# A change to a kernel

A Trainium2 kernel in Tile for eight cores. Each change is traced through the code before it is run; then its result is given, and at the end why.

## The inputs

From the reference program:

~~~python
D_MODEL = 2048
BATCH = 1
SEQ = 256
DEPTH = 1
POOL_WIDTH = D_MODEL // 2
POOL_WINDOWS = (2, 4, 8, 16)
POOL_GROUP = POOL_WIDTH // len(POOL_WINDOWS)
LRU_WIDTH = D_MODEL // 2
LRU_HEADS = 8
LRU_HEAD_DIM = LRU_WIDTH // LRU_HEADS
CONV_WIDTH = 4
LRU_C = 8.0
MIX_WIDTH = POOL_WIDTH + LRU_WIDTH
IN_PROJ_WIDTH = POOL_WIDTH + 2 * LRU_WIDTH
PEER_HEADS = 8
PEER_N_KEYS = 128
PEER_N_EXPERTS = PEER_N_KEYS * PEER_N_KEYS
PEER_D_KEY = 256
PEER_HALF = PEER_D_KEY // 2
PEER_TOPK = 16
PEER_CHUNK = 128
EPS = 1e-6
kernel_name = "hybrid_pool_rglru_peer_block"
_drawn_inputs = setup_float32
def setup_float32(seed: int = 0) -> dict:
    key = jax.random.key(0)
    ks = jax.random.split(key, 24)
    L = DEPTH
    f32 = jnp.float32
    def nrm(k, shape, scale):
        return jax.random.normal(k, shape, f32) * scale
    a0 = jax.random.uniform(ks[12], (L, LRU_WIDTH), f32, 0.9, 0.999) ** (1.0 / LRU_C)
    lru_lambda = jnp.log(a0) - jnp.log1p(-a0)
    return {
        "x": nrm(ks[0], (BATCH, SEQ, D_MODEL), 1.0),
        "norm1_g": 1.0 + nrm(ks[1], (L, D_MODEL), 0.02),
        "w_in": nrm(ks[2], (L, D_MODEL, IN_PROJ_WIDTH), D_MODEL ** -0.5),
        "pool_w": nrm(ks[3], (L, len(POOL_WINDOWS), POOL_GROUP, POOL_GROUP), POOL_GROUP ** -0.5),
        "pool_b": nrm(ks[4], (L, len(POOL_WINDOWS), POOL_GROUP), 0.01),
        "pool_scale": 1.0 + nrm(ks[5], (L, POOL_WIDTH), 0.02),
        "conv_w": nrm(ks[6], (L, CONV_WIDTH, LRU_WIDTH), CONV_WIDTH ** -0.5),
        "conv_b": nrm(ks[7], (L, LRU_WIDTH), 0.01),
        "gate_a_w": nrm(ks[8], (L, LRU_HEADS, LRU_HEAD_DIM, LRU_HEAD_DIM), LRU_HEAD_DIM ** -0.5),
        "gate_a_b": nrm(ks[9], (L, LRU_HEADS, LRU_HEAD_DIM), 0.01),
        "gate_x_w": nrm(ks[10], (L, LRU_HEADS, LRU_HEAD_DIM, LRU_HEAD_DIM), LRU_HEAD_DIM ** -0.5),
        "gate_x_b": nrm(ks[11], (L, LRU_HEADS, LRU_HEAD_DIM), 0.01),
        "lru_lambda": lru_lambda,
        "w_out": nrm(ks[13], (L, MIX_WIDTH, D_MODEL), MIX_WIDTH ** -0.5),
        "norm2_g": 1.0 + nrm(ks[14], (L, D_MODEL), 0.02),
        "peer_wq": nrm(ks[15], (L, D_MODEL, PEER_HEADS * PEER_D_KEY), D_MODEL ** -0.5),
        "peer_keys1": nrm(ks[16], (L, PEER_HEADS, PEER_N_KEYS, PEER_HALF), PEER_HALF ** -0.5),
        "peer_keys2": nrm(ks[17], (L, PEER_HEADS, PEER_N_KEYS, PEER_HALF), PEER_HALF ** -0.5),
        "peer_u": nrm(ks[18], (L, PEER_N_EXPERTS, D_MODEL), D_MODEL ** -0.5),
        "peer_v": nrm(ks[19], (L, PEER_N_EXPERTS, D_MODEL), PEER_HEADS ** -0.5),
        "norm_f_g": 1.0 + nrm(ks[20], (D_MODEL,), 0.02),
    }
def setup_float32(seed=0):
    import zlib
    import numpy as np
    out = dict(_drawn_inputs(seed))
    spreads = {}
    factors = {'pool_b': 4.14,
     'pool_scale': 2.853,
     'gate_a_b': 64.0,
     'gate_x_b': 64.0,
     'norm_f_g': 8.265,
     'conv_b': 4.642,
     'norm2_g': 4.314}
    for name, (base, spread) in spreads.items():
        noise = np.random.default_rng([zlib.crc32(name.encode()), seed]).standard_normal(out[name].shape)
        drawn = base * np.exp(spread * noise) if base else spread * noise
        out[name] = __import__('jax').numpy.asarray(drawn.astype(out[name].dtype))
    for name, factor in factors.items():
        out[name] = (out[name] * factor).astype(out[name].dtype)
    return out
def setup_inputs():
    return {k: jnp.asarray(v).astype(jnp.bfloat16) for k, v in setup_float32(0).items()}
~~~

## The kernel

This version passes the check below.

~~~python
import concourse.bass as bass
from concourse import mybir
BF = mybir.dt.bfloat16
F32 = mybir.dt.float32
U16 = mybir.dt.uint16
U32 = mybir.dt.uint32
ALU = mybir.AluOpType
ACTF = mybir.ActivationFunctionType
AX = mybir.AxisListType
RANK = ("core_a", "core_b", "hbm")
GROUPS = [list(range(8))]
EPS = 1e-6
NEG = -3.0e38
def input_shard_spec():
    return {
        "pool_w": (None, ("core_a", "core_b"), None, "hbm"),
        "pool_b": (None, ("core_a", "core_b"), "hbm"),
        "pool_scale": (None, RANK),
        "conv_w": (None, None, RANK),
        "conv_b": (None, RANK),
        "gate_a_w": (None, RANK, None, None),
        "gate_a_b": (None, RANK, None),
        "gate_x_w": (None, RANK, None, None),
        "gate_x_b": (None, RANK, None),
        "lru_lambda": (None, RANK),
        "w_out": (None, None, RANK),
        "peer_wq": (None, None, RANK),
        "peer_keys1": (None, RANK, None, None),
        "peer_keys2": (None, RANK, None, None),
        "peer_u": (None, RANK, None),
    }
def allgather(tc, out, in_, pattern, sizes=None, stream=None):
    from concourse.kernels.custom_comms import mesh
    mesh.tile_mesh_einops_device(
        tc, out, in_, repeat=pattern, sizes=sizes, replica_groups=GROUPS, stream=stream
    )
def alltoall(tc, out, in_, pattern, sizes=None, stream=None):
    from concourse.kernels.custom_comms import mesh
    mesh.tile_mesh_einops_device(
        tc, out, in_, rearrange=pattern, sizes=sizes, replica_groups=GROUPS, stream=stream
    )
def kernel(tc, ins, outs):
    nc = tc.nc
    ET = mybir.EngineType
    with (
        tc.tile_pool(name="sb", bufs=1) as sb,
        tc.tile_pool(name="ps", bufs=1, space=bass.MemoryType.PSUM) as ps,
    ):
        pid = nc.partition_id()
        with tc.manual_schedule(engines={ET.PE, ET.Activation, ET.DVE, ET.Pool, ET.SP}):
            body(tc, nc, sb, ps, pid, ins, outs)
def body(tc, nc, sb, ps, pid, ins, outs):
    V, S, T, G = nc.vector, nc.scalar, nc.tensor, nc.gpsimd
    def tile(shape, dt, name, tag=None, bufs=None):
        return sb.tile(shape, dt, name=name, tag=tag or name, bufs=bufs)
    def ps_t(shape, dt, name):
        return ps.tile(shape, dt, name=name, tag="T", bufs=2)
    def ps_m(shape, dt, name):
        return ps.tile(shape, dt, name=name, tag="M", bufs=2)
    def ps_a(shape, dt, name):
        return ps.tile(shape, dt, name=name, tag="A", bufs=4)
    def after(inst, mark):
        tc.add_manual_dep(inst, mark.name,
                          mybir.DependencyInfo(mybir.DependencyClass.Sync, mybir.DependencyReason.DATA),
                          reason="paced load")
    marks = tile([128, 4], F32, "marks")
    x_d = ins["x"][0]
    x = tile([128, 2, 2048], BF, "x", "slotX")
    for a in range(2):
        nc.sync.dma_start(out=x[:, a], in_=x_d[a * 128 : (a + 1) * 128, :])
    pr1 = tile([16, 128], BF, "pr1")
    pr2 = tile([10, 128], BF, "pr2")
    pr3 = tile([32, 128], BF, "pr3")
    S.dma_start(out=pr1[:], in_=ins["norm1_g"][0].rearrange("(k p) -> k p", p=128))
    S.dma_start(out=pr2[0:4], in_=ins["conv_w"][0])
    S.dma_start(out=pr2[4:5], in_=ins["conv_b"][:, :])
    S.dma_start(out=pr2[7:8], in_=ins["lru_lambda"][:, :])
    idf = tile([128, 128], F32, "idf")
    idb = tile([128, 128], BF, "idb")
    G.memset(idf[:], 0.0)
    G.affine_select(out=idf[:], in_=idf[:], compare_op=ALU.not_equal, fill=1.0, base=0,
                    pattern=[[-1, 128]], channel_multiplier=1)
    V.tensor_copy(out=idb[:], in_=idf[:])
    wtab = tile([128, 8], F32, "wtab")
    for g in range(4):
        G.memset(wtab[:, 2 * g : 2 * g + 2], float(2 << g))
    wcol = tile([128, 1], F32, "wcol")
    L = tile([128, 13, 256], F32, "L", "slotL")
    val, pm = L[:, 9:11], L[:, 11:13]
    tpos, P = tile([128, 17], F32, "tpos"), tile([128, 2, 256], BF, "P")
    G.iota(tpos[:], pattern=[[1, 17]], base=1, channel_multiplier=0, allow_small_or_imprecise_dtypes=True)
    G.tensor_copy(out=wcol[:], in_=wtab[:, bass.ds(pid, 1)])
    G.iota(val, pattern=[[-128, 2], [1, 256]], base=0, channel_multiplier=-1, allow_small_or_imprecise_dtypes=True)
    V.tensor_scalar(out=tpos[:], in0=tpos[:], scalar1=wcol[:], scalar2=None, op0=ALU.min)
    V.reciprocal(out=tpos[:], in_=tpos[:])
    rw = tpos[:, 16:17]
    V.tensor_scalar(out=tpos[:, 0:16], in0=tpos[:, 0:16], scalar1=wcol[:], scalar2=None, op0=ALU.mult)
    G.dma_start(out=pr2[5:6], in_=ins["gate_a_b"][0])
    G.dma_start(out=pr2[6:7], in_=ins["gate_x_b"][0])
    G.dma_start(out=pr2[8:9], in_=ins["pool_b"][0])
    G.dma_start(out=pr2[9:10], in_=ins["pool_scale"][:, :])
    wis = [tile([128, 8, 512], BF, f"wi{kh}", f"slotB{kh}") for kh in range(2)]
    wi_d = ins["w_in"][0].rearrange("(k p) c -> p k c", p=128)
    gw = tile([128, 2, 128], BF, "gw")
    pw = tile([128, 2, 128], BF, "pw")
    def load_wi(c0, c1, off):
        for kh in range(2):
            nc.sync.dma_start(out=wis[kh][:, :, c0:c1], in_=wi_d[:, kh * 8 : kh * 8 + 8, off])
    load_wi(256, 384, bass.ds(pid * 128 + 1024, 128))
    nc.sync.dma_start(out=gw[:, 0], in_=ins["gate_a_w"][0, 0])
    nc.sync.dma_start(out=gw[:, 1], in_=ins["gate_x_w"][0, 0])
    load_wi(0, 256, bass.ds((pid // 2) * 256, 256))
    nc.sync.dma_start(out=pw[:], in_=ins["pool_w"][0, 0].rearrange("(i p) j -> p i j", p=128))
    load_wi(384, 512, bass.ds(pid * 128 + 2048, 128))
    u_d = ins["peer_u"][0]
    u_st = {}
    def load_u(j, mark=None):
        jp, i = divmod(j, 2)
        if i == 0:
            tag = {3: "slotB0", 4: "slotB1"}.get(jp, "slotU")
            u_st[jp] = tile([128, 2, 2048], BF, f"u{jp}", tag, 3 if tag == "slotU" else None)
        d = nc.sync.dma_start(out=u_st[jp][:, i], in_=u_d[j * 128 : (j + 1) * 128, :])
        if mark is not None:
            after(d.ins, mark)
    load_u(0)
    load_u(1)
    wo = tile([128, 16, 256], BF, "wo", "slotO")
    nc.sync.dma_start(out=wo[:], in_=ins["w_out"][0].rearrange("(k p) c -> p k c", p=128))
    x_own = tile([128, 2, 256], BF, "x_own")
    nc.sync.dma_start(
        out=x_own[:], in_=x_d.rearrange("(a p) d -> p a d", p=128)[:, :, bass.ds(pid * 256, 256)]
    )
    nc.sync.dma_start(out=pr3[0:16], in_=ins["norm2_g"][0].rearrange("(k p) -> k p", p=128))
    nc.sync.dma_start(out=pr3[16:32], in_=ins["norm_f_g"][:].rearrange("(k p) -> k p", p=128))
    def warm(n, name):
        w = ps_m([128, 128], F32, name)
        for _ in range(n):
            T.matmul(w[:], lhsT=idb[:], rhs=idb[:], start=True, stop=True)
    pc = tile([128, 64], F32, "pc")
    g1c, g2c, gfc = pc[:, 0:16], pc[:, 32:48], pc[:, 48:64]
    cw = [pc[:, 16 + i : 17 + i] for i in range(4)]
    cb, gab, gxb, lam, pb, psc = (pc[:, 20 + i : 21 + i] for i in range(6))
    warm(18, "w0")
    p1 = ps_m([128, 16], BF, "p1")
    T.transpose(p1[:], pr1[:], idb[0:16, 0:16])
    V.tensor_copy(out=g1c, in_=p1[:])
    xg = tile([128, 16, 256], BF, "xg", "slotH", 1)
    ss = tile([128, 2], F32, "ss")
    r1 = tile([128, 2], F32, "r1")
    junk = tile([128, 2, 2048], BF, "junk", "slotO2")
    col = tile([128, 12], F32, "col")
    ab, ey, w1, lw, dd, ls = (col[:, i : i + 1] for i in range(6))
    p2 = ps_m([128, 10], BF, "p2")
    for a in range(2):
        S.activation(out=junk[:, a], in_=x[:, a], func=ACTF.Square, accum_out=ss[:, a : a + 1])
    for a in range(2):
        for h in range(2):
            tp = ps_t([128, 8, 128], BF, f"xT{a}{h}")
            for i in range(8):
                k = h * 8 + i
                T.transpose(tp[:, i], x[:, a, k * 128 : (k + 1) * 128], idb[:])
            V.tensor_tensor(out=xg[:, h * 8 : h * 8 + 8, a * 128 : (a + 1) * 128], in0=tp[:],
                            in1=g1c[:, h * 8 : h * 8 + 8].unsqueeze(2).to_broadcast([128, 8, 128]), op=ALU.mult)
    V.tensor_scalar(out=r1[:], in0=ss[:], scalar1=1.0 / 2048, scalar2=EPS, op0=ALU.mult, op1=ALU.add)
    T.transpose(p2[:], pr2[:], idb[0:10, 0:10])
    warm(4, "w1")
    nhalf = tile([128, 2], F32, "nhalf")
    G.memset(nhalf[:], -0.5)
    onesf = tile([128, 128], F32, "onesf")
    G.memset(onesf[:], 1.0)
    onesb = tile([128, 128], BF, "onesb")
    G.memset(onesb[:], 1.0)
    epsc = tile([128, 1], F32, "epsc")
    G.memset(epsc[:], EPS)
    def rstd(out, ss_ap):
        S.activation(out=out, in_=ss_ap, func=ACTF.Sqrt, scale=1.0 / 2048, bias=epsc[:])
        V.reciprocal(out=out, in_=out)
    pn = L[:, 7:9]
    G.tensor_scalar(out=pm, in0=val, scalar1=wcol[:], scalar2=rw, op0=ALU.is_lt, op1=ALU.mult)
    G.tensor_scalar(out=pn, in0=val, scalar1=0.0, scalar2=None, op0=ALU.is_ge)
    G.tensor_tensor(out=pm, in0=pm, in1=pn, op=ALU.mult)
    G.tensor_tensor(out=pm[:, 0, 0:16], in0=pm[:, 0, 0:16], in1=tpos[:, 0:16], op=ALU.mult)
    G.tensor_tensor(out=r1[:], in0=r1[:], in1=nhalf[:], op=ALU.pow)
    G.tensor_scalar(out=pn, in0=val, scalar1=0.0, scalar2=-1.0, op0=ALU.is_equal, op1=ALU.mult)
    G.tensor_tensor(out=P[:], in0=pm, in1=pn, op=ALU.add)
    V.tensor_copy(out=pc[:, 16:26], in_=p2[:])
    V.tensor_scalar(out=ab, in0=lam, scalar1=-1.0, scalar2=None, op0=ALU.mult)
    V.tensor_tensor(out=ab, in0=ab, in1=lam, op=ALU.min)
    S.activation(out=ey, in_=ab, func=ACTF.Exp)
    dgs = []
    for a in range(2):
        dg = tile([128, 128], F32, f"dg{a}")
        V.tensor_scalar(out=dg[:], in0=idf[:], scalar1=r1[:, a : a + 1], scalar2=None, op0=ALU.mult)
        dgs.append(dg)
    V.tensor_scalar(out=w1, in0=ey, scalar1=1.0, scalar2=None, op0=ALU.add)
    lru_ps = ps_a([128, 256], F32, "lru_ps")
    rb_ps = ps_m([128, 256], F32, "rb_ps")
    def lru_mm(kh):
        for k in range(kh * 8, kh * 8 + 8):
            T.matmul(lru_ps[:], lhsT=wis[kh][:, k % 8, 256:384], rhs=xg[:, k], start=k == 0, stop=k == 15)
    lru_mm(0)
    for a in range(2):
        T.matmul(rb_ps[:, a * 128 : (a + 1) * 128], lhsT=onesf[:], rhs=dgs[a][:], start=True, stop=True)
    lru_mm(1)
    rb1 = tile([128, 256], F32, "rb1")
    S.copy(out=rb1[:], in_=rb_ps[:])
    S.activation(out=lw, in_=w1, func=ACTF.Ln)
    S.activation(out=col[:, 10:11], in_=w1, func=ACTF.Tanh)
    up_ps = [ps_a([128, 256], F32, f"up_ps{a}") for a in range(2)]
    def pool_mm(kh):
        for k in range(kh * 8, kh * 8 + 8):
            for a in range(2):
                T.matmul(up_ps[a][:], lhsT=xg[:, k, a * 128 : (a + 1) * 128], rhs=wis[kh][:, k % 8, 0:256],
                         start=k == 0, stop=k == 15)
    xpad = tile([128, 3 + 256], F32, "xpad")
    V.memset(xpad[:, 0:3], 0.0)
    xc, ta, tx, aa, tn, a2, hs, gg = (L[:, i] for i in range(8))
    V.tensor_tensor(out=xpad[:, 3:], in0=lru_ps[:], in1=rb1[:], op=ALU.mult)
    V.tensor_scalar(out=xc, in0=xpad[:, 0:256], scalar1=cw[0], scalar2=cb, op0=ALU.mult, op1=ALU.add)
    for k in range(1, 4):
        V.scalar_tensor_tensor(out=xc, in0=xpad[:, k : k + 256], scalar=cw[k], in1=xc, op0=ALU.mult, op1=ALU.add)
    xcb = tile([128, 256], BF, "xcb")
    S.copy(out=xcb[:], in_=xc)
    V.tensor_scalar(out=dd, in0=w1, scalar1=-1.0, scalar2=1e-30, op0=ALU.add, op1=ALU.add)
    V.reciprocal(out=dd, in_=dd)
    V.scalar_tensor_tensor(out=lw, in0=lw, scalar=1e-30, in1=dd, op0=ALU.add, op1=ALU.mult)
    V.tensor_tensor(out=lw, in0=lw, in1=ey, op=ALU.mult)
    V.tensor_scalar(out=ls, in0=lam, scalar1=0.0, scalar2=None, op0=ALU.min)
    V.tensor_tensor(out=ls, in0=ls, in1=lw, op=ALU.subtract)
    ls4, nls4, hga, hgx = (col[:, 6 + i : 7 + i] for i in range(4))
    V.tensor_scalar(out=hga, in0=gab, scalar1=0.5, scalar2=None, op0=ALU.mult)
    V.tensor_scalar(out=hgx, in0=gxb, scalar1=0.5, scalar2=None, op0=ALU.mult)
    V.tensor_scalar(out=ls4, in0=ls, scalar1=4.0, scalar2=None, op0=ALU.mult)
    V.tensor_scalar(out=nls4, in0=ls, scalar1=-4.0, scalar2=None, op0=ALU.mult)
    pool_mm(0)
    ga_ps = ps_m([128, 256], F32, "ga_ps")
    T.matmul(ga_ps[:], lhsT=gw[:, 0], rhs=xcb[:], start=True, stop=True)
    gx_ps = ps_m([128, 256], F32, "gx_ps")
    T.matmul(gx_ps[:], lhsT=gw[:, 1], rhs=xcb[:], start=True, stop=True)
    pool_mm(1)
    S.activation(out=ta, in_=ga_ps[:], func=ACTF.Tanh, scale=0.5, bias=hga)
    S.activation(out=aa, in_=ta, func=ACTF.Exp, scale=ls4, bias=ls4)
    S.activation(out=tn, in_=ta, func=ACTF.Tanh, scale=nls4, bias=nls4)
    S.activation(out=tx, in_=gx_ps[:], func=ACTF.Tanh, scale=0.5, bias=hgx)
    V.tensor_tensor(out=a2, in0=aa, in1=aa, op=ALU.mult)
    V.scalar_tensor_tensor(out=tn, in0=a2, scalar=1.0, in1=tn, op0=ALU.add, op1=ALU.mult)
    S.activation(out=tn, in_=tn, func=ACTF.Sqrt)
    us = tile([128, 2, 256], BF, "us")
    for a in range(2):
        V.tensor_scalar(out=us[:, a], in0=up_ps[a][:], scalar1=r1[:, a : a + 1], scalar2=None, op0=ALU.mult)
    V.scalar_tensor_tensor(out=tx, in0=tx, scalar=1.0, in1=xc, op0=ALU.add, op1=ALU.mult)
    gat_ps = ps_a([128, 256], F32, "gat_ps")
    def gate_mm(kh):
        for k in range(kh * 8, kh * 8 + 8):
            T.matmul(gat_ps[:], lhsT=wis[kh][:, k % 8, 384:512], rhs=xg[:, k], start=k == 0, stop=k == 15)
    gate_mm(0)
    dps = ps_m([128, 2, 256], F32, "dps")
    for i in range(2):
        for a in range(2):
            T.matmul(dps[:, i], lhsT=us[:, a, i * 128 : (i + 1) * 128], rhs=P[:, a], start=a == 0, stop=a == 1)
    gate_mm(1)
    dT = tile([128, 2, 256], BF, "dT")
    S.copy(out=dT[:], in_=dps[:])
    S.activation(out=col[:, 10:11], in_=col[:, 10:11], func=ACTF.Gelu_apprx_tanh)
    yp_ps = ps_m([128, 256], F32, "yp_ps")
    for i in range(2):
        T.matmul(yp_ps[:], lhsT=pw[:, i], rhs=dT[:, i], start=i == 0, stop=i == 1)
    V.scalar_tensor_tensor(out=tx, in0=tx, scalar=0.5, in1=tn, op0=ALU.mult, op1=ALU.mult)
    V.tensor_tensor_scan(out=hs, data0=aa, data1=tx, initial=0.0, op0=ALU.mult, op1=ALU.add)
    V.tensor_tensor(out=gg, in0=gat_ps[:], in1=rb1[:], op=ALU.mult)
    S.activation(out=gg, in_=gg, func=ACTF.Gelu_apprx_tanh)
    yp = tile([128, 256], BF, "yp")
    V.tensor_scalar(out=yp[:], in0=yp_ps[:], scalar1=pb, scalar2=psc, op0=ALU.add, op1=ALU.mult)
    yl = tile([128, 256], BF, "yl")
    V.tensor_tensor(out=yl[:], in0=gg, in1=hs, op=ALU.mult)
    yall = tile([128, 2, 8, 256], BF, "yall", "slotX")
    allgather(tc, yall[:, 0], yp[:], "R p f -> S p R f", stream="yp")
    allgather(tc, yall[:, 1], yl[:], "R p f -> S p R f", stream="yl")
    m = G.memset(marks[:, 0:1], 0.0)
    wq = tile([128, 16, 256], BF, "wq", "slotQ")
    keys = tile([128, 2, 128], BF, "keys")
    d = nc.sync.dma_start(out=wq[:], in_=ins["peer_wq"][0].rearrange("(k p) c -> p k c", p=128))
    after(d.ins, m.ins)
    nc.sync.dma_start(out=keys[:, 0], in_=ins["peer_keys1"][0, 0])
    nc.sync.dma_start(out=keys[:, 1], in_=ins["peer_keys2"][0, 0])
    iota128 = tile([128, 128], BF, "iota128")
    G.iota(iota128[:], pattern=[[1, 128]], base=0, channel_multiplier=0, allow_small_or_imprecise_dtypes=True)
    iotaE = tile([128, 128], BF, "iotaE")
    G.iota(iotaE[:], pattern=[[8, 2], [16, 8], [1, 8]], base=0, channel_multiplier=0,
           allow_small_or_imprecise_dtypes=True)
    iotap = tile([128, 1], F32, "iotap")
    G.iota(iotap[:], pattern=[[0, 1]], base=0, channel_multiplier=1, allow_small_or_imprecise_dtypes=True)
    blk = tile([128, 128], F32, "blk")
    G.memset(blk[:], 0.0)
    G.affine_select(out=blk[:], in_=blk[:], compare_op=ALU.is_gt, fill=1.0, base=1 - 16,
                    pattern=[[-16, 8], [0, 16]], channel_multiplier=1)
    G.affine_select(out=blk[:], in_=blk[:], compare_op=ALU.is_ge, fill=0.0, base=0,
                    pattern=[[-16, 8], [0, 16]], channel_multiplier=1)
    p3 = ps_m([128, 32], BF, "p3")
    T.transpose(p3[:], pr3[:], idb[0:32, 0:32])
    V.tensor_copy(out=pc[:, 32:64], in_=p3[:])
    g2own = tile([128, 2], F32, "g2own")
    V.tensor_copy(out=g2own[:], in_=g2c[:, bass.ds(pid * 2, 2)])
    uTs = {}
    def make_uT_half(j, h, eng):
        jp, i2 = divmod(j, 2)
        if i2 == 0 and h == 0:
            uTs[jp] = tile([128, 2, 16, 128], BF, f"uT{jp}", f"slotT{jp}")
        tp = ps_t([128, 8, 128], BF, f"uTp{j}_{h}")
        for i in range(8):
            k = h * 8 + i
            T.transpose(tp[:, i], u_st[jp][:, i2, k * 128 : (k + 1) * 128], idb[:])
        dst = uTs[jp][:, i2, h * 8 : h * 8 + 8]
        if eng == "V":
            V.tensor_copy(out=dst, in_=tp[:])
        else:
            S.copy(out=dst, in_=tp[:])
    def make_uT(j, eng):
        for h in range(2):
            make_uT_half(j, h, eng[h])
    make_uT(0, "VS")
    make_uT(1, "VS")
    h_ps = [ps_a([128, 256], F32, f"h_ps{j}") for j in range(2)]
    for c in range(2):
        for j in range(2):
            for r in range(8):
                T.matmul(h_ps[j][:], lhsT=wo[:, c * 8 + r, j * 128 : (j + 1) * 128], rhs=yall[:, c, r],
                         start=c == 0 and r == 0, stop=c == 1 and r == 7)
            if c == 0:
                for a in range(2):
                    T.matmul(h_ps[j][:, a * 128 : (a + 1) * 128], lhsT=x_own[:, a, j * 128 : (j + 1) * 128],
                             rhs=idb[:], start=False, stop=False)
    hown = tile([128, 2, 256], F32, "hown")
    hpay = tile([128, 2, 256], BF, "hpay")
    for j in range(2):
        V.tensor_scalar(out=hpay[:, j], in0=h_ps[j][:], scalar1=g2own[:, j : j + 1], scalar2=None, op0=ALU.mult)
        S.copy(out=hown[:, j], in_=h_ps[j][:])
    hall = tile([128, 8, 2, 256], BF, "hall", "slotH", 1)
    allgather(tc, hall[:], hpay[:], "R p j f -> S p R j f", stream="h")
    m = G.memset(marks[:, 1:2], 0.0)
    load_u(2, m.ins)
    for j in range(3, 16):
        load_u(j)
    hres = tile([128, 8, 2, 2, 16], F32, "hres")
    def send_hres():
        alltoall(tc, hres[:], hown[:], "R p j (a S t) -> S p R j a t", sizes=dict(a=2, t=16), stream="hr")
    kT_ps = ps_m([128, 2, 128], BF, "kT_ps")
    for i in range(2):
        T.transpose(kT_ps[:, i], keys[:, i], idb[:])
    kT = tile([128, 2, 128], BF, "kT")
    V.tensor_copy(out=kT[:], in_=kT_ps[:])
    warm(24, "w2")
    qT = tile([128, 2, 256], BF, "qT")
    for i in range(2):
        q_ps = ps_a([128, 256], F32, f"q_ps{i}")
        for k in range(16):
            T.matmul(q_ps[:], lhsT=wq[:, k, i * 128 : (i + 1) * 128], rhs=hall[:, k // 2, k % 2],
                     start=k == 0, stop=k == 15)
        S.copy(out=qT[:, i], in_=q_ps[:])
    scs = []
    for a in range(2):
        s_ps = ps_a([128, 2, 128], F32, f"s_ps{a}")
        for i in range(2):
            T.matmul(s_ps[:, i], lhsT=qT[:, i, a * 128 : (a + 1) * 128], rhs=kT[:, i], start=True, stop=True)
        sc = tile([128, 2, 128], F32, f"sc{a}")
        S.copy(out=sc[:], in_=s_ps[:])
        scs.append(sc)
    SSb = tile([128, 2, 2048], BF, "SSb", "slotL")
    SS = SSb[:, 0:1].rearrange("p x (s j a t) -> p x s j a t", s=8, j=8, a=2)
    SS1 = SSb[:, 1].rearrange("p (x s j t) -> p x s j t", x=2, s=8, j=8)
    SR = tile([128, 8, 256], BF, "SR")
    SR1 = tile([128, 2, 8, 128], BF, "SR1")
    sa_ps = {}
    def stage_a(j, part=None, kh=None):
        jp, i2 = divmod(j, 2)
        n0, n1 = (0, 256) if part is None else (part * 128, part * 128 + 128)
        if i2 == 0 and kh != 1:
            sa_ps[jp, part] = ps_a([128, 2, n1 - n0], F32, f"sa{jp}_{part}")
        sa = sa_ps[jp, part][:, i2]
        for k in range(16) if kh is None else range(kh * 8, kh * 8 + 8):
            T.matmul(sa, lhsT=uTs[jp][:, i2, k], rhs=hall[:, k // 2, k % 2, n0:n1], start=k == 0, stop=k == 15)
        if kh == 0:
            return
        if part is None:
            dst = SS[:, 0, :, j].rearrange("p s a t -> p a s t")
            src = sa.rearrange("p (a s t) -> p a s t", a=2, s=8)
        else:
            dst = SS1[:, part, :, j - 8]
            src = sa.rearrange("p (s t) -> p s t", s=8)
        S.copy(out=dst, in_=src)
    def exchange_s(part=None):
        if part is None:
            alltoall(tc, SR[:], SS[:, 0].rearrange("p s j a t -> p s (j a t)"), "R p S f -> S p R f", stream="s")
        else:
            alltoall(tc, SR1[:, part], SS1[:, part].rearrange("p s j t -> p s (j t)"), "R p S f -> S p R f",
                     stream=f"s{part}")
    iota16 = iota128[:, 0:16]
    I3s = []
    def topk(a):
        sc = scs[a]
        v16 = tile([128, 2, 16], F32, f"v16{a}", "v16", 2)
        ix = tile([128, 2, 16], U16, f"ix{a}", "ix", 2)
        for i in range(2):
            tmp = tile([128, 128], F32, f"mr{a}{i}", "mr", 2)
            V.max(out=v16[:, i, 0:8], in_=sc[:, i])
            V.match_replace(out=tmp[:], in_to_replace=v16[:, i, 0:8], in_values=sc[:, i], imm_value=NEG)
            V.max(out=v16[:, i, 8:16], in_=tmp[:])
            V.max_index(out=ix[:, i, 0:8], in_max=v16[:, i, 0:8], in_values=sc[:, i])
            V.max_index(out=ix[:, i, 8:16], in_max=v16[:, i, 8:16], in_values=tmp[:])
        ixb = tile([128, 2, 16], BF, f"ixb{a}", "ixb", 2)
        V.tensor_copy(out=ixb[:], in_=ix[:])
        cand = tile([128, 16, 16], F32, f"cand{a}", "cand", 1)
        V.tensor_tensor(out=cand[:], in0=v16[:, 0].unsqueeze(2).to_broadcast([128, 16, 16]),
                        in1=v16[:, 1].unsqueeze(1).to_broadcast([128, 16, 16]), op=ALU.add)
        tv = tile([128, 16], F32, f"tv{a}", "tv", 2)
        pos = tile([128, 16], U16, f"pos{a}", "pos", 2)
        cf = cand[:].rearrange("p a b -> p (a b)")
        tmp2 = tile([128, 256], F32, f"mc{a}", "mc", 1)
        V.max(out=tv[:, 0:8], in_=cf)
        V.match_replace(out=tmp2[:], in_to_replace=tv[:, 0:8], in_values=cf, imm_value=NEG)
        V.max(out=tv[:, 8:16], in_=tmp2[:])
        V.max_index(out=pos[:, 0:8], in_max=tv[:, 0:8], in_values=cf)
        V.max_index(out=pos[:, 8:16], in_max=tv[:, 8:16], in_values=tmp2[:])
        pab = tile([128, 2, 16], U16, f"pab{a}", "pab", 2)
        V.tensor_scalar(out=pab[:, 0], in0=pos[:], scalar1=4, scalar2=None, op0=ALU.logical_shift_right)
        V.tensor_scalar(out=pab[:, 1], in0=pos[:], scalar1=15, scalar2=None, op0=ALU.bitwise_and)
        pabf = tile([128, 2, 16], BF, f"pabf{a}", "pabf", 2)
        V.tensor_copy(out=pabf[:], in_=pab[:])
        eq = tile([128, 2, 16, 16], BF, f"eq{a}", "eq", 1)
        V.tensor_tensor(out=eq[:], in0=pabf[:].unsqueeze(3).to_broadcast([128, 2, 16, 16]),
                        in1=iota16.unsqueeze(1).unsqueeze(1).to_broadcast([128, 2, 16, 16]), op=ALU.is_equal)
        V.tensor_tensor(out=eq[:], in0=eq[:], in1=ixb[:].unsqueeze(2).to_broadcast([128, 2, 16, 16]), op=ALU.mult)
        I3 = tile([128, 3, 16], F32, f"I3{a}", "I3", 2)
        V.tensor_reduce(out=I3[:, 0:2], in_=eq[:], axis=AX.X, op=ALU.add)
        V.tensor_scalar(out=I3[:, 2], in0=tv[:], scalar1=tv[:, 0:1], scalar2=None, op0=ALU.subtract)
        I3s.append(I3)
    rts = []
    idxu = tile([128, 2, 16], U32, "idxu")
    i2b = tile([128, 2, 16], BF, "i2b")
    i1b = tile([128, 2, 16], BF, "i1b")
    def send_routes(a):
        pt_ps = ps_m([16, 3, 128], F32, f"pt_ps{a}")
        for c in range(3):
            T.transpose(pt_ps[:, c], I3s[a][:, c], idf[:])
        pay = tile([16, 3, 128], F32, f"pay{a}", "pay", 2)
        S.copy(out=pay[:], in_=pt_ps[:])
        rt = tile([128, 3, 16], F32, f"rt{a}")
        alltoall(tc, rt[:], pay[:], "R k c (S t) -> S (R k) c t", sizes=dict(t=16), stream=f"rt{a}")
        rts.append(rt)
    def decode_routes(a):
        rt = rts[a]
        ti = tile([128, 16], F32, f"ti{a}")
        G.tensor_scalar(out=ti[:], in0=rt[:, 0], scalar1=128.0, scalar2=None, op0=ALU.mult)
        G.tensor_tensor(out=ti[:], in0=ti[:], in1=rt[:, 1], op=ALU.add)
        G.tensor_copy(out=idxu[:, a], in_=ti[:])
        G.tensor_copy(out=i2b[:, a], in_=rt[:, 1])
        G.tensor_copy(out=i1b[:, a], in_=rt[:, 0])
    O2 = tile([128, 32, 128], BF, "O2", "slotO2")
    i2f = i2b[:].rearrange("p a t -> p (a t)")
    def one_hots(g):
        bp = ps_m([128, 4, 128], F32, f"bp{g}")
        for i in range(4):
            t = g * 4 + i
            T.matmul(bp[:, i], lhsT=i2f[:, t : t + 1].to_broadcast([128, 128]), rhs=idb[:], start=True, stop=True)
        V.tensor_scalar(out=O2[:, g * 4 : g * 4 + 4], in0=bp[:], scalar1=iotap[:], scalar2=None, op0=ALU.is_equal)
    O1 = tile([128, 2, 16, 128], BF, "O1", "slotB0")
    def one_hots1(a):
        V.tensor_tensor(out=O1[:, a], in0=i1b[:, a].unsqueeze(2).to_broadcast([128, 16, 128]),
                        in1=iotaE[:].unsqueeze(1).to_broadcast([128, 16, 128]), op=ALU.is_equal)
    selh = tile([128, 2, 4, 8], F32, "selh")
    def extract(half, g):
        e_ps = ps_a([128, 8, 64], F32, f"e_ps{half}{g}")
        for i in range(8):
            if half == 0:
                sv = SR[:].rearrange("p c (j t) -> p (c j) t", j=8)[:, :, g * 8 + i]
            else:
                sv = SR1[:, g // 2].rearrange("p c (j t) -> p (c j) t", j=8)[:, :, (g % 2) * 8 + i]
            T.matmul(e_ps[:, i], lhsT=O2[:, g * 8 + i], rhs=sv, start=True, stop=True)
        pr = tile([128, 8, 64], F32, f"pr{half}{g}", "pr", 1)
        V.tensor_tensor(out=pr[:], in0=e_ps[:],
                        in1=O1[:, g // 2, (g % 2) * 8 : (g % 2) * 8 + 8, half * 64 : half * 64 + 64], op=ALU.mult)
        V.tensor_reduce(out=selh[:, half, g], in_=pr[:], axis=AX.X, op=ALU.add)
    v_d = ins["peer_v"][0]
    vslots = ["slotX", "slotO", "slotQ", "slotB1"]
    vslots += [f"slotT{i}" for i in range(4)] + ["slotU"] * 3 + [f"slotT{i}" for i in range(4, 8)] + ["slotX"]
    vts = []
    def gather(n):
        tag = vslots[n]
        vt = tile([128, 2, 2048], BF, f"v{n}", tag, 3 if tag == "slotU" else None)
        for i in range(2):
            a, t = divmod(n * 2 + i, 16)
            G.indirect_dma_start(out=vt[:, i], out_offset=None, in_=v_d,
                                 in_offset=bass.IndirectOffsetOnAxis(ap=idxu[:, a, t : t + 1], axis=0))
        vts.append(vt)
    rb2 = tile([128, 2, 16], F32, "rb2")
    sqh = tile([128, 16, 32], BF, "sqh")
    def norm2_squares():
        S.activation(out=sqh[:], in_=hres[:].rearrange("p r j a t -> p (r j) (a t)"), func=ACTF.Square)
    def norm2():
        n_ps = ps_m([128, 32], F32, "n_ps")
        for c in range(16):
            T.matmul(n_ps[:], lhsT=onesb[:], rhs=sqh[:, c], start=c == 0, stop=c == 15)
        rstd(rb2[:].rearrange("p a t -> p (a t)"), n_ps[:])
    gate = tile([128, 2, 16], F32, "gate")
    def softmax_exp():
        for a in range(2):
            V.tensor_tensor(out=gate[:, a], in0=rts[a][:, 2], in1=rb2[:, a], op=ALU.mult)
        S.activation(out=gate[:], in_=gate[:], func=ACTF.Exp)
    def softmax():
        z_ps = ps_m([128, 2, 16], F32, "z_ps")
        T.matmul(z_ps[:], lhsT=blk[:], rhs=gate[:], start=True, stop=True)
        rz = tile([128, 2, 16], F32, "rz")
        V.reciprocal(out=rz[:], in_=z_ps[:])
        V.tensor_tensor(out=gate[:], in0=gate[:], in1=rz[:], op=ALU.mult)
    sel = tile([128, 4, 8], F32, "sel")
    wb = tile([128, 4, 8], BF, "wb")
    wbt = wb[:].rearrange("p g t -> p (g t)")
    rb2g = rb2[:].rearrange("p a (g t) -> p (a g) t", g=2)
    gateg = gate[:].rearrange("p a (g t) -> p (a g) t", g=2)
    def weights(g):
        V.tensor_tensor(out=sel[:, g], in0=selh[:, 0, g], in1=selh[:, 1, g], op=ALU.add)
        V.tensor_tensor(out=sel[:, g], in0=sel[:, g], in1=rb2g[:, g], op=ALU.mult)
        S.activation(out=sel[:, g], in_=sel[:, g], func=ACTF.Gelu_apprx_tanh)
        V.tensor_tensor(out=wb[:, g], in0=sel[:, g], in1=gateg[:, g], op=ALU.mult)
    fins = []
    od = outs[0][0].rearrange("(a r t) (c f) -> a t c r f", a=2, r=8, f=256)
    o_pss = {}
    hresf = hres[:].rearrange("p r j a t -> p (r j) (a t)")
    def mix(g0, n, t0, t1):
        if g0 not in o_pss:
            o_pss[g0] = ps_a([128, 16, n], F32, f"o_ps{g0}")
        o_ps = o_pss[g0]
        for t in range(t0, t1):
            m, i = divmod(t, 2)
            for c in range(16):
                T.matmul(o_ps[:, c, t - g0 : t - g0 + 1], lhsT=vts[m][:, i, c * 128 : (c + 1) * 128],
                         rhs=wbt[:, t : t + 1], start=True, stop=True)
    def finish_tokens(g0, n, slot):
        y = tile([128, 16, n], F32, f"y{g0}")
        V.tensor_tensor(out=y[:], in0=o_pss[g0][:], in1=hresf[:, :, g0 : g0 + n], op=ALU.add)
        sqf = tile([128, 16, n], BF, f"sqf{g0}")
        S.activation(out=sqf[:], in_=y[:], func=ACTF.Square)
        f_ps = ps_m([128, n], F32, f"f_ps{g0}")
        for c in range(16):
            T.matmul(f_ps[:], lhsT=onesb[:], rhs=sqf[:, c], start=c == 0, stop=c == 15)
        V.tensor_tensor(out=y[:], in0=y[:], in1=gfc.unsqueeze(2).to_broadcast([128, 16, n]), op=ALU.mult)
        rf = tile([128, n], F32, f"rf{g0}")
        rstd(rf[:], f_ps[:])
        yo = tile([128, 2, n, 8], BF, f"yo{g0}")
        V.tensor_tensor(out=yo[:].rearrange("p i t c -> p c i t"), in0=y[:].rearrange("p (c i) t -> p c i t", i=2),
                        in1=rf[:].unsqueeze(1).unsqueeze(1).to_broadcast([128, 8, 2, n]), op=ALU.mult)
        yt_ps = ps_m([n * 8, 2, 128], BF, f"yt_ps{g0}")
        for i in range(2):
            T.transpose(yt_ps[:, i], yo[:, i].rearrange("p t c -> p (t c)"), idb[:])
        yt = tile([n * 8, 256], BF, f"yt{g0}")
        V.tensor_copy(out=yt[:], in_=yt_ps[:].rearrange("p i d -> p (i d)"))
        if not fins:
            fins.append(tile([128, 3, 8, 256], BF, "fins", "slotL"))
        fin = fins[0][0 : n * 8, slot]
        allgather(tc, fin, yt[:], "R p f -> S p R f", stream=f"f{slot}")
        a, t0 = divmod(g0, 16)
        nc.sync.dma_start(out=od[a, t0 : t0 + n].rearrange("t c r f -> (t c) r f"), in_=fin)
    def step(j, lead, eng="SS", part=None):
        for kh in range(2):
            if lead is not None:
                make_uT_half(lead, kh, eng[kh])
            stage_a(j, part, kh)
    topk(0)
    topk(1)
    make_uT(2, "SS")
    step(0, 3)
    step(1, 4)
    send_routes(0)
    decode_routes(0)
    send_hres()
    step(2, 5)
    step(3, 6)
    for n in range(3):
        gather(n)
    step(4, 7)
    send_routes(1)
    gather(3)
    decode_routes(1)
    one_hots1(0)
    step(5, 8)
    one_hots(0)
    one_hots(1)
    step(6, 9)
    one_hots(2)
    one_hots(3)
    one_hots1(1)
    step(7, 10)
    exchange_s()
    for n in range(4, 8):
        gather(n)
    norm2_squares()
    step(8, 11, "SS", 0)
    one_hots(4)
    step(9, 12, "SS", 0)
    one_hots(5)
    norm2()
    softmax_exp()
    step(10, 13, "SS", 0)
    one_hots(6)
    step(11, 14, "SS", 0)
    extract(0, 0)
    one_hots(7)
    softmax()
    step(12, 15, "SS", 0)
    extract(0, 1)
    step(13, None, "SS", 0)
    extract(0, 2)
    step(14, None, "SS", 0)
    extract(0, 3)
    step(15, None, "SS", 0)
    exchange_s(0)
    for n in range(8, 11):
        gather(n)
    for j in range(8, 16):
        step(j, None, None, 1)
        if j == 13:
            extract(1, 0)
        if j == 14:
            extract(1, 1)
    weights(0)
    weights(1)
    exchange_s(1)
    gather(11)
    gather(12)
    mix(0, 16, 0, 2)
    gather(13)
    gather(14)
    gather(15)
    mix(0, 16, 2, 10)
    extract(1, 2)
    extract(1, 3)
    weights(2)
    weights(3)
    mix(0, 16, 10, 16)
    mix(16, 8, 16, 18)
    finish_tokens(0, 16, 0)
    mix(16, 8, 18, 24)
    mix(24, 8, 24, 26)
    finish_tokens(16, 8, 1)
    mix(24, 8, 26, 32)
    finish_tokens(24, 8, 2)
~~~

## The check

Each version is built for the chip and then run in the instruction-level simulator with its race detector on. The run must end, and the outputs must be finite and agree with the reference within bounds. A version can fail by a data race, a semaphore race, a deadlock, NaN or inf, wrong values, a read of memory that it has not written, or a refusal by the build. The simulator fills memory that was never written with NaN and refuses most reads of bytes that still belong to an earlier tile. Tile gives a tile its slot at its first write; tiles of one tag take their slots in the order in which the code first writes them, while other ready work may be reordered; a deadlock over slots is found when the kernel is built. The race detector takes semaphore waits and drains, with what follows from them, as order. Queue order serves between TensorE's matmuls and transposes, except in the row-tile case below; on another engine it does not order a compute instruction's write after an earlier compute instruction's read, whatever the distance. It also counts as data races, when nothing orders them, two engines on one PSUM bank and 32-partition quadrant, reads included; two matmuls from different row tiles of one tiling mode into one bank and quadrant; and two Pool instructions in which different Q7 cores both read or both write the same 16 partitions, the cores being counted from each operand's start partition. A wait on an engine's compute instruction covers its earlier compute instructions. Most reads of SBUF or PSUM bytes last written under another tensor's name are refused, padding included.

## Change 1, to the kernel above

~~~diff
--- before.py
+++ after.py
@@ -132,6 +132,7 @@
     )
     nc.sync.dma_start(out=pr3[0:16], in_=ins["norm2_g"][0].rearrange("(k p) -> k p", p=128))
     nc.sync.dma_start(out=pr3[16:32], in_=ins["norm_f_g"][:].rearrange("(k p) -> k p", p=128))
+    load_u(2)
     def warm(n, name):
         w = ps_m([128, 128], F32, name)
         for _ in range(n):
@@ -283,6 +284,7 @@
     after(d.ins, m.ins)
     nc.sync.dma_start(out=keys[:, 0], in_=ins["peer_keys1"][0, 0])
     nc.sync.dma_start(out=keys[:, 1], in_=ins["peer_keys2"][0, 0])
+    load_u(3)
     iota128 = tile([128, 128], BF, "iota128")
     G.iota(iota128[:], pattern=[[1, 128]], base=0, channel_multiplier=0, allow_small_or_imprecise_dtypes=True)
     iotaE = tile([128, 128], BF, "iotaE")
@@ -338,8 +340,8 @@
     hall = tile([128, 8, 2, 256], BF, "hall", "slotH", 1)
     allgather(tc, hall[:], hpay[:], "R p j f -> S p R j f", stream="h")
     m = G.memset(marks[:, 1:2], 0.0)
-    load_u(2, m.ins)
-    for j in range(3, 16):
+    load_u(4, m.ins)
+    for j in range(5, 16):
         load_u(j)
     hres = tile([128, 8, 2, 2, 16], F32, "hres")
     def send_hres():
@@ -349,7 +351,8 @@
         T.transpose(kT_ps[:, i], keys[:, i], idb[:])
     kT = tile([128, 2, 128], BF, "kT")
     V.tensor_copy(out=kT[:], in_=kT_ps[:])
-    warm(24, "w2")
+    make_uT(2, "VS")
+    make_uT(3, "VS")
     qT = tile([128, 2, 256], BF, "qT")
     for i in range(2):
         q_ps = ps_a([128, 256], F32, f"q_ps{i}")
@@ -374,9 +377,9 @@
     def stage_a(j, part=None, kh=None):
         jp, i2 = divmod(j, 2)
         n0, n1 = (0, 256) if part is None else (part * 128, part * 128 + 128)
-        if i2 == 0 and kh != 1:
-            sa_ps[jp, part] = ps_a([128, 2, n1 - n0], F32, f"sa{jp}_{part}")
-        sa = sa_ps[jp, part][:, i2]
+        if kh != 1:
+            sa_ps[j] = ps_a([128, n1 - n0], F32, f"sa{j}_{part}")
+        sa = sa_ps[j][:]
         for k in range(16) if kh is None else range(kh * 8, kh * 8 + 8):
             T.matmul(sa, lhsT=uTs[jp][:, i2, k], rhs=hall[:, k // 2, k % 2, n0:n1], start=k == 0, stop=k == 15)
         if kh == 0:
@@ -535,29 +538,38 @@
             for c in range(16):
                 T.matmul(o_ps[:, c, t - g0 : t - g0 + 1], lhsT=vts[m][:, i, c * 128 : (c + 1) * 128],
                          rhs=wbt[:, t : t + 1], start=True, stop=True)
-    def finish_tokens(g0, n, slot):
+    fst = {}
+    def finish_a(g0, n):
         y = tile([128, 16, n], F32, f"y{g0}")
         V.tensor_tensor(out=y[:], in0=o_pss[g0][:], in1=hresf[:, :, g0 : g0 + n], op=ALU.add)
         sqf = tile([128, 16, n], BF, f"sqf{g0}")
         S.activation(out=sqf[:], in_=y[:], func=ACTF.Square)
-        f_ps = ps_m([128, n], F32, f"f_ps{g0}")
-        for c in range(16):
-            T.matmul(f_ps[:], lhsT=onesb[:], rhs=sqf[:, c], start=c == 0, stop=c == 15)
-        V.tensor_tensor(out=y[:], in0=y[:], in1=gfc.unsqueeze(2).to_broadcast([128, 16, n]), op=ALU.mult)
-        rf = tile([128, n], F32, f"rf{g0}")
-        rstd(rf[:], f_ps[:])
         yo = tile([128, 2, n, 8], BF, f"yo{g0}")
         V.tensor_tensor(out=yo[:].rearrange("p i t c -> p c i t"), in0=y[:].rearrange("p (c i) t -> p c i t", i=2),
-                        in1=rf[:].unsqueeze(1).unsqueeze(1).to_broadcast([128, 8, 2, n]), op=ALU.mult)
+                        in1=gfc.rearrange("p (c i) -> p c i", i=2).unsqueeze(3).to_broadcast([128, 8, 2, n]),
+                        op=ALU.mult)
+        fst[g0] = (sqf, yo)
+    def finish_b(g0, n):
+        sqf, yo = fst[g0]
         yt_ps = ps_m([n * 8, 2, 128], BF, f"yt_ps{g0}")
         for i in range(2):
             T.transpose(yt_ps[:, i], yo[:, i].rearrange("p t c -> p (t c)"), idb[:])
+        f_ps = ps_m([n * 8, 1], F32, f"f_ps{g0}")
+        for c in range(16):
+            T.matmul(f_ps[:], lhsT=sqf[:, c].unsqueeze(2).to_broadcast([128, n, 8]), rhs=onesb[:, 0:1],
+                     start=c == 0, stop=c == 15)
+        rf = tile([128, 1], F32, f"rf{g0}")
+        S.activation(out=rf[0 : n * 8], in_=f_ps[:], func=ACTF.Sqrt, scale=1.0 / 2048, bias=epsc[0 : n * 8])
+        V.reciprocal(out=rf[0 : n * 8], in_=rf[0 : n * 8])
         yt = tile([n * 8, 256], BF, f"yt{g0}")
-        V.tensor_copy(out=yt[:], in_=yt_ps[:].rearrange("p i d -> p (i d)"))
+        V.tensor_scalar(out=yt[:], in0=yt_ps[:].rearrange("p i d -> p (i d)"), scalar1=rf[0 : n * 8], scalar2=None,
+                        op0=ALU.mult)
+        fst[g0] = yt
+    def finish_c(g0, n, slot):
         if not fins:
             fins.append(tile([128, 3, 8, 256], BF, "fins", "slotL"))
         fin = fins[0][0 : n * 8, slot]
-        allgather(tc, fin, yt[:], "R p f -> S p R f", stream=f"f{slot}")
+        allgather(tc, fin, fst[g0][:], "R p f -> S p R f", stream=f"f{slot}")
         a, t0 = divmod(g0, 16)
         nc.sync.dma_start(out=od[a, t0 : t0 + n].rearrange("t c r f -> (t c) r f"), in_=fin)
     def step(j, lead, eng="SS", part=None):
@@ -567,63 +579,63 @@
             stage_a(j, part, kh)
     topk(0)
     topk(1)
-    make_uT(2, "SS")
-    step(0, 3)
-    step(1, 4)
+    step(0, 4)
+    step(1, 5)
     send_routes(0)
     decode_routes(0)
     send_hres()
-    step(2, 5)
-    step(3, 6)
+    step(2, 6)
+    step(3, 7)
     for n in range(3):
         gather(n)
-    step(4, 7)
     send_routes(1)
+    step(4, 8)
     gather(3)
     decode_routes(1)
     one_hots1(0)
-    step(5, 8)
+    step(5, 9)
     one_hots(0)
     one_hots(1)
-    step(6, 9)
+    step(6, 10)
     one_hots(2)
     one_hots(3)
     one_hots1(1)
-    step(7, 10)
+    step(7, 11)
     exchange_s()
     for n in range(4, 8):
         gather(n)
+    step(8, 12, "SS", 0)
+    one_hots(4)
+    step(9, 13, "SS", 0)
+    one_hots(5)
+    step(10, 14, "SS", 0)
+    one_hots(6)
+    step(11, 15, "SS", 0)
     norm2_squares()
-    step(8, 11, "SS", 0)
-    one_hots(4)
-    step(9, 12, "SS", 0)
-    one_hots(5)
+    extract(0, 0)
+    one_hots(7)
+    step(12, None, "SS", 0)
     norm2()
     softmax_exp()
-    step(10, 13, "SS", 0)
-    one_hots(6)
-    step(11, 14, "SS", 0)
-    extract(0, 0)
-    one_hots(7)
-    softmax()
-    step(12, 15, "SS", 0)
     extract(0, 1)
     step(13, None, "SS", 0)
     extract(0, 2)
     step(14, None, "SS", 0)
+    softmax()
     extract(0, 3)
     step(15, None, "SS", 0)
     exchange_s(0)
+    S.activation(out=col[:, 10:11], in_=col[:, 10:11], func=ACTF.Gelu_apprx_tanh)
     for n in range(8, 11):
         gather(n)
     for j in range(8, 16):
         step(j, None, None, 1)
-        if j == 13:
+        if j == 11:
             extract(1, 0)
-        if j == 14:
+        if j == 12:
             extract(1, 1)
-    weights(0)
-    weights(1)
+            weights(0)
+            weights(1)
     exchange_s(1)
     gather(11)
     gather(12)
@@ -631,16 +643,23 @@
     gather(13)
     gather(14)
     gather(15)
-    mix(0, 16, 2, 10)
+    mix(0, 16, 2, 7)
     extract(1, 2)
     extract(1, 3)
     weights(2)
     weights(3)
-    mix(0, 16, 10, 16)
-    mix(16, 8, 16, 18)
-    finish_tokens(0, 16, 0)
-    mix(16, 8, 18, 24)
-    mix(24, 8, 24, 26)
-    finish_tokens(16, 8, 1)
-    mix(24, 8, 26, 32)
-    finish_tokens(24, 8, 2)
+    S.activation(out=col[:, 11:12], in_=epsc[:], func=ACTF.Sqrt)
+    mix(0, 16, 7, 16)
+    finish_a(0, 16)
+    mix(16, 8, 16, 20)
+    finish_b(0, 16)
+    finish_c(0, 16, 0)
+    mix(16, 8, 20, 24)
+    finish_a(16, 8)
+    mix(24, 8, 24, 28)
+    finish_b(16, 8)
+    finish_c(16, 8, 1)
+    mix(24, 8, 28, 32)
+    finish_a(24, 8)
+    finish_b(24, 8)
+    finish_c(24, 8, 2)
~~~

### Trace

1. Hunks in order.
 - `load_u(2)` moves up and allocates u1 (tag slotU, 3 buffers); `load_u(3)` goes after the keys; the paced load becomes j=4 and the range starts at 5.
 - `warm(24, "w2")` (tag M) becomes `make_uT(2, "VS")` and `make_uT(3, "VS")` (tag T, slotT1).
 - `stage_a` takes one tag-A bank per j instead of one per pair.
 - `finish_tokens` splits into a/b/c; the sum of squares becomes `f_ps` [n*8,1], and the scaling moves after the transpose.
 - The step schedule shifts its lead by one. `send_routes(1)`, norm2, softmax, extracts, weights and mix ranges move; two dummy activations write `col` 10 and 11.

2. Does slotU still rotate? Sequence of first writes: u0 (j 0,1), u1 (2,3), u2 (4,5), then u5, u6, u7, then v8, v9, v10. u3 goes to slotB0 and u4 to slotB1. u5 takes u0's slot after `make_uT(0)` and `make_uT(1)`; u6 waits for the transposes of j=2,3, now ahead of the q matmuls; u7 waits for j=4,5, read in `step(0, 4)` and `step(1, 5)`. Those steps need u2, loaded earlier on the same SP queue than u7. No load waits on something behind it. `load_u(3)` finds `u_st[1]` because i==1.

3. Is every uT made, once, before use? Up front: 0, 1, 2, 3. Steps 0 to 11 carry leads 4 to 15. `step(0)` reads uT0, `step(7)` reads j=7 made in `step(3, 7)`, `step(15)` reads j=15 made in `step(11, 15)`. No j is missing or doubled. The eight tags slotT0..7 hold one tile each until the gathers.

4. Does a gather now wait on a release that lies behind it? `gather(3)` goes to slotB1, held by u4 (j 8,9). `step(4, 8)` is ahead of it, `step(5, 9)` after it. Pool waits there for PE's transposes of j=9. Between them, PE needs `stage_a(5)` and `one_hots1(0)` is only DVE work. `one_hots1(0)` reads `i1b[:, 0]`, written by `decode_routes(0)`, ahead of gather(3) on Pool. `one_hots(0)` follows `step(5, 9)` on PE and reads `i2b` columns 0..3, also from decode 0. `one_hots1(1)` needs `decode_routes(1)`, behind gather(3) on Pool, and comes after `step(6, 10)`. PE reaches j=9 without anything from Pool after gather(3), so there is no cycle. O1 in slotB0 needs u3's j=6,7 transposed: `step(3, 7)` is ahead.

5. Later gathers. 4..7 use slotT0..3, whose last readers are `stage_a(0..7)`, all issued. 8..10 use slotU after j=10..15, done by `step(11, 15)`. 11..14 use slotT4..7, read last in the part-1 loop, which precedes them. 15 takes slotX from v0; its readers are `mix(0, 16, 0, 2)`, ahead of `gather(15)`.

6. Tag A, 4 banks. `sa_ps[j]` is at most [128,256] fp32, 1 KiB, created at kh=0 and reused at kh=1; part 1 overwrites the dictionary entry after part 0 was copied out in code. `src = sa.rearrange("p (a s t) -> p a s t", a=2, s=8)` gets a 256-wide AP, and part 0/1 a 128-wide one. Each bank has one PE group and one ACT reader. The first writes are all PE's, in code order. At the end the live set is o_ps0, two e_ps, o_ps16; o_ps24 takes a bank that `extract(1, 2)` released through DVE's multiply. That queue does not depend on o_ps24.

7. `send_routes(1)` before `step(4, 8)`: PE waits for I3 of topk(1) on DVE. topk reads only `scs`; its DVE predecessors are the two early uT copies, which PE has already fed. It closes. `pay` has two buffers and `pt_ps` one M bank.

8. Moved reads. `extract(0, 0)` reads O2 0..7, from `one_hots(0)` and `one_hots(1)`; `extract(0, 2)` reads 16..23, from 4 and 5; `extract(0, 3)` reads 24..31, with `one_hots(7)` before it. `softmax` runs before any `weights`. `norm2` needs `sqh`, written after `step(11)`. `extract(1, 0)` after j=11 and `extract(1, 1)` after j=12 read `SR1[:, 0]`, sent by `exchange_s(0)` before the loop. `weights(0)` and `weights(1)` stand in `if j == 12`, after both. The `weights` calls for g=2,3 precede `mix(16, 8, 16, 20)`.

9. Mix coverage: 0–2, 2–7, 7–16; 16–20, 20–24; 24–28, 28–32. t=7 gives m=3, i=1, present. Each column is a single start/stop matmul; clearing bits over the bank harms nothing, since the Trainium skill (PSUM) says `first_mm` clears bits, not data.

10. `finish_a`: `gfc` [128,16] becomes [128,8,2], then broadcasts to [128,8,2,n]; it matches y's "p c i t". Column c*2+i is features (c*2+i)*128+p, as in y's (r j). The AP rank is that of the replaced multiply. `y` is no longer overwritten.

11. `finish_b`: is the row layout right? `yt_ps` row is t*8+c. `f_ps` row comes from lhsT `sqf[:, c].unsqueeze(2).to_broadcast([128, n, 8])`, column t*8+c', all eight holding token t. rhs `onesb[:, 0:1]` sums over 128 partitions and 16 chunks accumulate with start at c==0, stop at c==15. So row t*8+c' holds token t's sum of squares, and `rf` scales the right row.

12. Is that lhsT legal? Size 128 or 64 columns, K=128, bf16, N=1. A stride-0 stationary operand is already used in `i2f[:, t : t + 1].to_broadcast([128, 128])`; here it has two free dims. The Trainium skill's SBUF page describes an operand as one start address with step/count pairs, which holds [n, step 1] and [8, step 0]. Whether the builder insists on a 2-D stationary operand is not printed; that is residual risk.

13. Rest of `finish_b`: `rf[0 : n * 8]`, `epsc[0 : n * 8]` and `f_ps` agree in partitions, and all of the range is written. `tensor_scalar` reads one PSUM tensor plus an SBUF scalar. `yt_ps` and `f_ps` take the two M banks together; the next call's two tiles wait for ACT's `Sqrt` and DVE's scaling, which need nothing from that call. No cycle. Rounding y*g to bf16 and again after scaling adds about one bf16 rounding, about the size of the output's own.

14. Dummy activations: `col[:, 10:11]` was written by Tanh and Gelu earlier, finite; `col[:, 11:12]` is written from `epsc` and never read. SBUF: `rf` shrinks, no new tile grows. `fins` in slotL first written after `exchange_s(1)`, SSb's last read.

15. Weighing: no fault traced. The riskiest new access is the two-dim broadcast stationary operand; the step/count form of an operand and the matching n*8 sizes close it. The forecast is that it will pass, with a builder refusal as the remaining doubt.

Verdict before the run: it passes the check (chance of passing: 86 in 100).

### Result

The version was refused by the build.

~~~text
AssertionError: matmul: the stationary operand (lhsT) lowers to [[256, 128], [1, 16], [0, 8]], which must be a [K, M] pattern with exactly one free dimension (got 3 dims including the partition dim); slice or rearrange lhsT so its free dims merge (the compiler back end: "RHS AP can only have one free dimension")
~~~

## Trying a fix

The refused operand is `sqf[:, c].unsqueeze(2).to_broadcast([128, n, 8])` in `finish_b`. At n=16 it lowers to [256, 128], the partition dim over a 16*16 row, then [1, 16] for tokens and [0, 8] for the repeat. Steps 1 and 0 cannot merge, while the builder takes one free dimension; `i2f[:, t : t + 1].to_broadcast([128, 128])` has only one. The change set it off by turning the matmul round. To keep the turned matmul, the repair supplies n*8 adjacent columns, each token eight times. `Square` can write those copies itself, keeping the row layout and the late scaling. New space would be 4096 bytes against 512 for the first group, so the tile goes into slotH, whose 8192-byte `hall` is last read in the part-1 loop. All three groups use the same mended lines.

~~~diff
--- before.py
+++ after.py
@@ -543,6 +543,6 @@
         y = tile([128, 16, n], F32, f"y{g0}")
         V.tensor_tensor(out=y[:], in0=o_pss[g0][:], in1=hresf[:, :, g0 : g0 + n], op=ALU.add)
-        sqf = tile([128, 16, n], BF, f"sqf{g0}")
-        S.activation(out=sqf[:], in_=y[:], func=ACTF.Square)
+        sqf = tile([128, 16, n, 8], BF, f"sqf{g0}", "slotH", 1)
+        S.activation(out=sqf[:], in_=y[:].unsqueeze(3).to_broadcast([128, 16, n, 8]), func=ACTF.Square)
         yo = tile([128, 2, n, 8], BF, f"yo{g0}")
         V.tensor_tensor(out=yo[:].rearrange("p i t c -> p c i t"), in0=y[:].rearrange("p (c i) t -> p c i t", i=2),
@@ -557,5 +557,5 @@
         f_ps = ps_m([n * 8, 1], F32, f"f_ps{g0}")
         for c in range(16):
-            T.matmul(f_ps[:], lhsT=sqf[:, c].unsqueeze(2).to_broadcast([128, n, 8]), rhs=onesb[:, 0:1],
+            T.matmul(f_ps[:], lhsT=sqf[:, c].rearrange("p t e -> p (t e)"), rhs=onesb[:, 0:1],
                      start=c == 0, stop=c == 15)
         rf = tile([128, 1], F32, f"rf{g0}")
~~~

Each chunk now lowers to [K, n*8] with step 1, and row t*8+e still receives token t. The largest new tile takes 4096 of slotH's 8192 bytes. Its one buffer passes from `hall` to the three groups in code order, and each `finish_b` reads its tile before the next `finish_a` writes, so no cycle arises. The remaining risks are the broadcast input of an activation and a second fault that the refusal hid in the reordered tail. Chance of passing: 85 in 100.

The patched version passed the check.

The run confirms that the repeated squares with one merged free dimension build and pass; the patched version was not run on a chip. The patch cures the fault and keeps the turned matmul. It gives up the compact tile: `Square` writes eight copies, and the three groups share one slotH buffer. A VectorE copy of the compact `sqf` could widen it instead. The slot choice was not tested apart from the widening.

## Why change 1 failed

The rule comes from the message: for a matmul like this one, without DoubleRow, a stationary operand must lower to exactly one free dimension, so a repeat can stay a broadcast only where nothing else remains free. Before the change, this sum took the plain two-dimensional `onesb[:]` as `lhsT` and `sqf[:, c]` as the moving operand. The broadcast over tokens and chunks stood on VectorE inputs, where several free dimensions were already in use.

On a chip. The build refuses this version, so no program exists and nothing reaches a chip.

The trace in hindsight. Step 12 went wrong. It saw the two free dimensions, then argued from "one start address with step/count pairs, which holds [n, step 1] and [8, step 0]", and left the builder's view as "residual risk". The SBUF page's account is of operands in general, while the builder holds a stationary operand to exactly one free dimension. Every other `lhsT` in the printed kernel reduces to one free pair: plain slices, or a single column broadcast. Writing out the pairs would have shown that these do not merge. Step 15 then took the same argument as the closing line.

Step 4's "Between them, PE needs `stage_a(5)`" is loose: in `step(5, 9)` the halves of j=9's transposes alternate with `stage_a(5)`, and its second half comes after the transposes. The conclusion of no cycle is unaffected. Step 7's "topk reads only `scs`" leaves out `iota16`, a slice of `iota128` that Pool writes well ahead of `topk`; its conclusion stands too.

To carry over. When a change makes a matmul's `lhsT` from a broadcast or a multi-dimensional view, write its step/count pairs and check that the free ones merge into one; that a similar broadcast of a single column builds does not cover a view that keeps another free dimension.
